# A change to a kernel

A Trainium2 kernel in raw Bass. Each change is traced through the code before it is run; then its result is given, and at the end why.

## The inputs

From the reference program:

~~~python
D_MODEL = 2048
BATCH = 1
SEQ = 512
DEPTH = 1
DEC_BATCH = 8
DEC_SEQ = 4
PAST_LEN = 2048
PAGE_SIZE = 128
MIX_WIDTH = D_MODEL
MLA_WIDTH = MIX_WIDTH // 2
CMLP_WIDTH = MIX_WIDTH - MLA_WIDTH
V_HEAD = 128
MLA_HEADS = MLA_WIDTH // V_HEAD
QK_NOPE = 128
QK_ROPE = 64
Q_RANK = 512
KV_RANK = 256
CHUNK = 128
CMLP_GW = 128
CMLP_GROUPS = CMLP_WIDTH // CMLP_GW
D_IN = Q_RANK + KV_RANK + QK_ROPE + 2 * CMLP_WIDTH
MEM_LEN = 256
MEM_HEADS = 4
MEM_HD = 128
MEM_INNER = MEM_HEADS * MEM_HD
D_FF = 4 * D_MODEL
Q_BLOCK = 128
ROPE_THETA = 10000.0
EPS = 1e-6
MLA_SCALE = (QK_NOPE + QK_ROPE) ** -0.5
kernel_name = 'hymba_mla_chunkmlp_decoder_step'
~~~

The reference program's inputs, by name, type and shape:

~~~text
x_prompt: float32 [1, 512, 2048]
x_sample: float32 [8, 4, 2048]
cache_kv_latent: float32 [1, 160, 128, 256]
cache_k_rope: float32 [1, 160, 128, 64]
cache_mem_k: float32 [1, 8, 256, 4, 128]
cache_mem_v: float32 [1, 8, 256, 4, 128]
page_table: int32 [8, 16]
mem_prompt: float32 [1, 256, 2048]
norm_mix_g: float32 [1, 2048]
w_in: float32 [1, 2048, 2880]
q_norm_g: float32 [1, 512]
w_q_up: float32 [1, 512, 1536]
kv_norm_g: float32 [1, 256]
w_uk: float32 [1, 256, 8, 128]
w_uv: float32 [1, 256, 8, 128]
v_norm_g: float32 [1, 1024]
w_spatial: float32 [1, 8, 128, 128]
b_spatial: float32 [1, 8, 128]
attn_out_g: float32 [1, 1024]
cmlp_out_g: float32 [1, 1024]
w_out: float32 [1, 2048, 2048]
norm_mem_g: float32 [1, 2048]
mem_in_g: float32 [1, 2048]
w_mem_q: float32 [1, 2048, 512]
w_mem_k: float32 [1, 2048, 512]
w_mem_v: float32 [1, 2048, 512]
w_mem_o: float32 [1, 512, 2048]
norm_ffn_g: float32 [1, 2048]
w_ffn_up: float32 [1, 2048, 8192]
w_ffn_down: float32 [1, 8192, 2048]
final_norm_g: float32 [2048]
~~~

## The kernel

This version passes the check below. Parts that the changes do not touch are left out, as marked.

~~~python
from contextlib import ExitStack
import concourse.bass as bass
from concourse import mybir
F32 = mybir.dt.float32
F32R = mybir.dt.float32r
I32 = mybir.dt.int32
ALU = mybir.AluOpType
ACT = mybir.ActivationFunctionType
AX = mybir.AxisListType.X
P = 128
D = 2048
KD = D // P
NP, NB, TS = 512, 8, 4
NS = NB * TS
TOK = NP + NS
HALF = TOK // 2
HEADS, ROPE, RT = 8, 64, 2
PAST, PAGE = 2048, 128
PAGES = PAST // PAGE
QUART = PAGES // 4
MEM, MH = 256, 4
MB = MEM // P
FFN_CHUNKS, CHUNK_TILES = 8, 8
EPS = 1e-6
MLA_SCALE = float((128 + ROPE) ** -0.5)
MEM_SCALE = float(128 ** -0.5)
PASSES = ((0, 0), (0, 1), (1, 0))
Z_Q, Z_KV, Z_PE, Z_V, Z_U, Z_TILES = 0, 4, 6, 7, 15, 23
U_IN, U_MEMK, U_MEMV = 0, 46, 54
U_QUP, U_KV, U_OUT, U_MEMQ, U_MEMO, U_FFN = 62, 68, 72, 104, 112, 120
UNITS = U_FFN + FFN_CHUNKS * 32
# ... lines 32 to 41 left out
GAINS = {}
# ... lines 43 to 48 left out
C_ID, C_ONE, C_COS, C_SIN = 0, 128, 256, 256 + TOK
C_CAUSAL = C_SIN + TOK
C_TRIL = C_CAUSAL + 128
C_BLOCK = C_TRIL + 128
C_NEW = C_BLOCK + NS
N_CONST = C_NEW + NB * NS
class Chain:
    def __init__(self, eng, sem):
        self.eng, self.sem, self.n, self.loop = eng, sem, 0, None
    def __call__(self, ins):
        ins.then_inc(self.sem, 1)
        self.n += 1
        self.eng.wait_ge(self.sem, self.n if self.loop is None else self.loop + self.n)
    def enter(self, i, per):
        self.base, self.per, self.n0 = self.n, per, self.n
        self.loop, self.n = i * per + self.base, 0
# ... lines 65 to 71 stand in the diff
        ARENA = 16512
        del arena
        at_end = [ARENA]
        def place(name, shape, dt, at):
            size = 4
            for s in shape[1:]:
                size *= s
            assert at % 32 == 0 and at + size <= 229344, (name, at, size)
            return nc.alloc_sbuf_tensor_at(name, shape, dt, offset=at)
        def fixed(name, shape, dt=F32):
            t = place(name, shape, dt, at_end[0])
            size = 4
            for s in shape[1:]:
                size *= s
            at_end[0] += (size + 31) // 32 * 32
            return t
        def sem(name):
            return ctx.enter_context(nc.semaphore(name))
        RAW = fixed("raw", [P, 4, 8, 128])
# ... lines 91 to 99 stand in the diff
        PES = fixed("k_rope_sample", [ROPE, NS])
        KNAT = fixed("latent_sample_rows", [NS, RT * 128])
        HM = fixed("head_max", [P, 4])
        HN = fixed("head_bias", [P, 4])
        HS = fixed("head_sum", [P, 4])
# ... lines 105 to 118 stand in the diff
        T = TOK * 4
        XG = place("xg", [P, 2, KD, TOK], F32R, TB)
        Z = place("z", [P, Z_TILES, TOK], F32, TB + 32 * T)
        X = place("x", [P, KD, TOK], F32, TB + 32 * T)
# ... lines 123 to 131 left out
        KVH = place("latent_split", [P, 2, RT, TOK], F32R, TB + 50176)
        PEH = place("k_rope_split", [P, 2, NP], F32R, TB + 58880)
        VT = place("v_rows", [P, 4, 1024], F32, TB)
        VTS = place("v_rows_sample", [NS, 1024], F32, TB + 16384)
        Q = place("q_heads", [P, 12, TOK], F32, TB + 60 * T)
# ... lines 137 to 143 stand in the diff
        VH = place("v_head_split", [P, 2, 4, 128], F32R, TB + 24576)
        NAT = place("page_rows", [P, PAGES, 256], F32, TB + 28672)
        PTH = []
        off = 45056
# ... lines 148 to 154 stand in the diff
        QM = place("mem_q", [P, MH, TOK], F32, TB + 48 * T)
        QMH = [place(f"mem_q_split{s}", [P, 2, NP], F32R, TB + 113152 + 4096 * s) for s in range(2)]
        PTM = place("mem_probs_t", [P, 2, MB, NP], F32R, TB + 121344)
        KMR = place("mem_k_raw", [P, MH, MEM], F32, TB + 129536)
# ... lines 159 to 161 left out
        CK = place("cache_k_sb", [P, NB, MH, MEM], F32, TB)
        CV = place("cache_v_sb", [P, NB, MB, 512], F32, TB + 32768)
# ... lines 164 to 167 left out
        PSUM = ctx.enter_context(nc.psum_tensor("psum", [P, 8, 512], F32))
        ident, ones = C[:, C_ID:C_ID + 128], C[:, C_ONE:C_ONE + 128]
        P_AT = (0, 128, 384, 768)
        ld_c, ld_g, ld_m, ld_sp, ld_uk, ld_uv, ld_x2, ld_mk, ld_ck, ld_pg = [
# ... lines 172 to 178 stand in the diff
        vch = sem("vector_steps")
        xg_hi, xg_lo = sem("split_hi"), sem("split_lo")
        sq, added, stat_sum, root, rstd = [sem(n) for n in "squared added squares_summed rooted rstd_ready".split()]
        eps_ok = sem("eps_ready")
        m_scaled, m_hi, m_lo = sem("mem_scaled"), sem("mem_hi"), sem("mem_lo")
        q_n, kv_n, pe_n, v_n = sem("q_normed"), sem("latent_normed"), sem("k_rope_ready"), sem("v_normed")
        gelu = sem("gelu_done")
        pj_hi, pj_lo = sem("proj_hi"), sem("proj_lo")
        tr, tr_out = sem("transposed"), sem("transposed_out")
# ... lines 188 to 200 stand in the diff
        msc, mnb, mex, mpn, mpt, mpth, mptl, mpv, mo = [
            sem(n) for n in ("mem_scored mem_bias_ready mem_exp mem_probs_ready mem_probs_t mem_probs_t_hi "
                             "mem_probs_t_lo mem_valued mem_head_out").split()]
        cs = sem("mem_sample_pe")
        cd = sem("mem_sample_dve")
        ca = sem("mem_sample_act")
        oh, olo = sem("mem_out_hi"), sem("mem_out_lo")
        fsq = sem("ffn_squared")
        ks_ok, half_used, sum_ok = sem("sample_latents_kept"), sem("unit_half_used"), sem("residual_squares_summed")
        h_lo = sem("ffn_hidden_lo")
# ... lines 211 to 249 stand in the diff
            sp.wait_ge(st_y, 64)
        @block.gpsimd
        def _(pool):
            pool.sem_inc(w_lo, 4)
            with pool.Fori(0, UNITS // 4) as i:
                for s in range(4):
                    pool.wait_ge(w_hi, i * 4 + (s + 1))
                    nc.gpsimd.tensor_tensor(HL[s % 2][:, 1, :, :], RAW[:, s, :, :], HL[s % 2][:, 0, :, :].bitcast(F32),
                                            ALU.subtract).then_inc(w_lo, 1)
# ... lines 259 to 264 stand in the diff
            act.dma_start(C[:, :], consts).then_inc(ld_c, 16)
            act.dma_start(MR[:, :, :], mem_t).then_inc(ld_m, 16)
            act.dma_start(PTAB[:, :], pages).then_inc(ld_pg, 16)
            act.dma_start(WT[:, :, :], w_sp_t).then_inc(ld_sp, 16)
            act.dma_start(W4[:, :, :], w_sp_4).then_inc(ld_sp, 16)
            act.dma_start(BS[:, :, :], b_sp).then_inc(ld_sp, 16)
            def hi(n):
                act.wait_ge(ld_w[n % 4], 16 * (n // 4 + 1))
                if n >= 2:
                    act.wait_ge(w_used, n - 1)
                nc.scalar.copy(HL[n % 2][:, 0, :, :], RAW[:, n % 4, :, :]).then_inc(w_hi, 1)
            def hi_loop(i, k, first, per=4):
                n = first + k
                act.wait_ge(ld_w[n % 4], (i * (per // 4) + (n // 4 + 1)) * 16)
                act.wait_ge(w_used, i * per + (n - 1))
                nc.scalar.copy(HL[n % 2][:, 0, :, :], RAW[:, n % 4, :, :]).then_inc(w_hi, 1)
            def square(name, k, src, w=TOK):
                if k == 0:
# ... lines 283 to 285 left out
                    nc.scalar.activation(ACC[:, 0:w], src, ACT.Square).then_inc(sq, 1)
# ... lines 287 to 291 left out
                nc.scalar.activation(TMP[k % 2][:, 0:w], src, ACT.Square).then_inc(sq, 1)
            def sqrt(name, dst, bank, width, w, free):
# ... lines 294 to 296 left out
                if w == TOK:
                    src = PSUM[:, bank:bank + 2, 0:HALF]
                    out = dst[:, :].rearrange("p (a n) -> p a n", a=2)
                else:
                    src, out = PSUM[:, bank, 0:w], dst[:, 0:w]
                nc.scalar.activation(out, src, ACT.Sqrt, bias=EPSC[:, 0:1], scale=1.0 / width).then_inc(root, 1)
            act.wait_ge(ld_g, 16)
            for k in range(KD):
                act.wait_ge(ld_x[k // 4], 16)
                nc.scalar.activation(XG[:, 0, k, :], X[:, k, :], ACT.Copy, scale=G[:, k:k + 1]).then_inc(xg_hi, 1)
# ... lines 307 to 358 left out
            def proj_hi(dst, src, ready, value):
                act.wait_ge(ready, value)
                nc.scalar.copy(dst, src).then_inc(pj_hi, 1)
# ... lines 362 to 369 left out
            act.dma_start(kv_t, Z[:, Z_KV:Z_KV + RT, :]).then_inc(st_out, 16)
            act.dma_start(pe_t, Z[0:ROPE, Z_PE, :]).then_inc(st_out, 16)
# ... lines 372 to 377 left out
            act.dma_start(WUK[:, :, :], w_uk_t).then_inc(ld_uk, 16)
# ... lines 379 to 393 left out
            sqrt("c", RX, 6, 1024, TOK, [(kv_n, 2)])
            for n in range(66, 72):
                hi(n)
            act.wait_ge(qabs_out, 2)
# ... lines 398 to 406 stand in the diff
                        last = nc.scalar.activation(PR[:, P_AT[qb]:P_AT[qb] + n], PSUM[:, qb, 0:n], ACT.Exp,
# ... lines 408 to 425 stand in the diff
                square("a", k, Q[:, k, :])
            sqrt("a", RX, 6, 1024, TOK, [(c_n, 8)])
            hi(74)
            for k in range(8):
                act.wait_ge(a_n, k + 1)
                nc.scalar.copy(XG[:, 0, 8 + k, :], Q[:, k, :]).then_inc(a_hi, 1)
            act.wait_ge(a_lo, 16)
            act.dma_start(X[:, :, :], x_t).then_inc(ld_x2, 16)
# ... lines 434 to 442 left out
            def split_hi(name, first):
                for k in range(KD):
                    act.wait_ge(w_used, first)
                    act.wait_ge(t_out, {"x2": G_MEMQ, "x3": G_FFN}[name])
                    nc.scalar.activation(XG[:, 0, k, :], X[:, k, :], ACT.Copy,
                                         scale=G[:, GAINS[name] + k:GAINS[name] + k + 1]).then_inc(xg_hi, 1)
            split_hi("x2", U_MEMQ)
            act.wait_ge(ld_mk, 32)
            nc.scalar.copy(KMH[:, 0, :, :], KMR[:, :, :]).then_inc(kmh, 1)
            hi(106)
            nc.scalar.copy(VMH[:, 0, :, :], VMR[:, :, :]).then_inc(kmh, 1)
# ... lines 454 to 460 left out
            for h in range(MH):
# ... lines 462 to 464 left out
                nc.scalar.copy(QMH[h % 2][:, 0, :], QM[:, h, 0:NP]).then_inc(qmh, 1)
                act.wait_ge(mnb, h + 1)
                for qb in range(4):
                    last = nc.scalar.activation(PM[:, qb, :], PSUM[:, qb, 0:MEM], ACT.Exp, bias=HN[:, qb:qb + 1],
                                                scale=MEM_SCALE, accum_out=HS[:, qb:qb + 1])
                last.then_inc(mex, 1)
                for mb in range(MB):
                    act.wait_ge(mpt, 2 * h + mb + 1)
                    nc.scalar.copy(PTM[:, 0, mb, :], PSUM[:, 4 + mb, :]).then_inc(mpth, 1)
            act.wait_ge(cd, 3)
            nc.scalar.activation(PMS[:, 0:256], PMS[:, 0:256], ACT.Exp, scale=MEM_SCALE).then_inc(ca, 1)
            for k in range(MH):
                act.wait_ge(cd, 6)
                nc.scalar.copy(OMH[:, 0, k, :], QM[:, k, :]).then_inc(oh, 1)
# ... lines 479 to 507 left out
        def _(dve):
            step = Chain(dve, vch)
            tt, ts, stt = nc.vector.tensor_tensor, nc.vector.tensor_scalar, nc.vector.scalar_tensor_tensor
# ... lines 511 to 564 left out
            def rope(t):
# ... lines 566 to 653 left out
            for j in range(2, 12):
                q_out(j)
                if j == 5:
                    invert("c", RX)
                    for k in range(8):
                        g = GAINS["c"] + k
                        stt(Z[:, Z_U + k, :], Z[:, Z_U + k, :], G[:, g:g + 1], RX[:, :], ALU.mult, ALU.mult)\
                            .then_inc(c_n, 1)
            dve.wait_ge(t_out, G_QUP + 12)
            dve.wait_ge(st_out, 48)
            for h in range(4):
                dve.wait_ge(sc, h + 1)
                g = G_KV + h
                nc.vector.tensor_copy(KK[:, h, :], PSUM[:, 2 * (g % 2), :]).then_inc(t_out, 1)
            for j in range(2):
                rope(Q[:, 8 + j, :]).then_inc(q_ready, 1)
                dve.wait_ge(q_ready, j + 1)
            for kb in range(4):
                dve.wait_ge(sc, 5 + kb)
                g = G_KV + 4 + kb
                nc.vector.tensor_copy(VV[:, kb, 0:512], PSUM[:, 2 * (g % 2), :]).then_inc(t_out, 1)
            for j in range(2, 4):
                rope(Q[:, 8 + j, :]).then_inc(q_ready, 1)
                dve.wait_ge(q_ready, j + 1)
            for h in range(4, 8):
                dve.wait_ge(sc, 9 + h - 4)
                g = G_KV + 8 + h - 4
                nc.vector.tensor_copy(KK[:, h, :], PSUM[:, 2 * (g % 2), :]).then_inc(t_out, 1)
            for kb in range(4):
                dve.wait_ge(sc, 13 + kb)
# ... lines 684 to 690 left out
            for h in range(HEADS):
                src = Q[ROPE * (h % 2):ROPE * (h % 2) + ROPE, 8 + h // 2, NP:TOK].rearrange("p (b t) -> p b t", b=NB)
                last = nc.vector.tensor_copy(QRS[:, :, h, :], src)
            step(last)
            nc.vector.memset(PTH[3][:, 0, 0:128].bitcast(F32), 0.0)
            step(nc.vector.memset(PTH[3][:, 1, 0:128].bitcast(F32), 0.0))
            dve.wait_ge(qabs_out, 2)
            dve.wait_ge(t_out, G_KV + 16)
            def stage_qk(h, pair, hp, link):
                r = slice(ROPE * hp, ROPE * hp + ROPE)
# ... lines 701 to 781 stand in the diff
                tt(XG[:, 1, k, :], Z[:, Z_U + k, :], XG[:, 0, k, :].bitcast(F32), ALU.subtract).then_inc(a_lo, 1)
            dve.wait_ge(uvs, 1)
            nc.vector.tensor_copy(Q[:, 0:HEADS, NP:TOK], PSUM[:, 4, 0:HEADS * NS].rearrange("p (h s) -> p h s", h=HEADS))\
                .then_inc(uvs_out, 1)
            accumulate("a")
            invert("a", RX)
            for k in range(8):
                g = GAINS["a"] + k
                stt(Q[:, k, :], Q[:, k, :], G[:, g:g + 1], RX[:, :], ALU.mult, ALU.mult).then_inc(a_n, 1)
            for k in range(8):
                dve.wait_ge(a_hi, 9 + k)
                tt(XG[:, 1, 8 + k, :], Q[:, k, :], XG[:, 0, 8 + k, :].bitcast(F32), ALU.subtract).then_inc(a_lo, 1)
            def residual_loop(first_g, done, units_per_pair, trips, tiles=2):
                with dve.Fori(0, trips) as i:
                    step.enter(i, 2 * tiles)
                    for k in range(tiles):
# ... lines 798 to 801 left out
                        tt(x2, x2, banks(g), ALU.add).then_inc(t_out, 1)
# ... lines 803 to 812 left out
            dve.sem_inc(sum_ok, 1)
            split_lo("x2", 16)
            dve.wait_ge(kmh, 1)
            tt(KMH[:, 1, :, :], KMR[:, :, :], KMH[:, 0, :, :].bitcast(F32), ALU.subtract).then_inc(kml, 1)
            dve.wait_ge(kmh, 2)
            tt(VMH[:, 1, :, :], VMR[:, :, :], VMH[:, 0, :, :].bitcast(F32), ALU.subtract).then_inc(kml, 1)
            invert("x2", RX)
            for h in range(MH):
                g = G_MEMQ + h
                dve.wait_ge(w_used, U_MEMQ + 2 * h + 2)
                tt(two(QM[:, h, :]), banks(g), two(RX[:, :]), ALU.mult).then_inc(t_out, 1)
            for h in range(MH):
# ... lines 825 to 829 left out
                ts(HN[:, :], HM[:, :], -MEM_SCALE, None, ALU.mult).then_inc(mnb, 1)
# ... lines 831 to 846 left out
            ts(MDG[:, 0:128], ident, MQ[:, 0:1], None, ALU.mult).then_inc(cd, 1)
# ... lines 848 to 853 left out
            tt(MXM[:, 256:384], PMS[:, 0:128], PMS[:, 128:256], ALU.add).then_inc(cd, 1)
# ... lines 855 to 860 left out
            nc.vector.tensor_copy(QM[:, :, NP:TOK].rearrange("p h (b t) -> p h b t", b=NB),
                                  PSUM[:, 5, 0:128].rearrange("p (b h t) -> p h b t", b=NB, h=MH)).then_inc(cd, 1)
            for k in range(MH):
                dve.wait_ge(oh, k + 1)
                tt(OMH[:, 1, k, :], QM[:, k, :], OMH[:, 0, k, :].bitcast(F32), ALU.subtract).then_inc(olo, 1)
            step(nc.vector.memset(ACC[:, :], 0.0))
            residual_loop(G_MEMO, ((half_used, 7), (w_used, U_MEMO + 1)), 1, 8)
            dve.sem_inc(sum_ok, 1)
            split_lo("x3", 32)
            invert("x3", RX)
            with dve.Fori(0, FFN_CHUNKS) as c:
                with dve.Fori(0, CHUNK_TILES // 2) as p:
                    for t in range(2):
# ... lines 874 to 877 left out
                        stt(two(TMP[0][:, :]), banks(g), 0.0, two(RX[:, :]), ALU.max, ALU.mult).then_inc(t_out, 1)
# ... lines 879 to 881 left out
                        ts(hh, hs, 1.0, None, ALU.mult).then_inc(h_lo, 1)
                        dve.wait_ge(h_lo, j * 2 + 1)
                        tt(H[:, 1, bass.ds(p * 2 + t, 1), :], hs, hh.bitcast(F32), ALU.subtract).then_inc(h_lo, 1)
                with dve.Fori(0, 4) as p:
                    for t in range(4):
                        g = G_FFN + CHUNK_TILES + t
                        xs = X[:, bass.ds(p * 4 + t, 1), :].rearrange("p a (b n) -> p (a b) n", b=2)
                        dve.wait_ge(w_used, c * 32 + p * 4 + (U_FFN + 16 + t + 1))
                        tt(xs, xs, banks(g), ALU.add).then_inc(t_out, 1)
            accumulate("x4")
            invert("x4", RX)
            for k in range(KD):
                g = GAINS["x4"] + k
                stt(X[:, k, :], X[:, k, :], G[:, g:g + 1], RX[:, :], ALU.mult, ALU.mult).then_inc(y_ok, 1)
# ... lines 896 to 904 stand in the diff
                    for half in range(2):
                        last = mm(PSUM[:, s + half, 0:HALF], HL[slot][:, wp, blk, :],
                                  src[:, xp, k, HALF * half:HALF * (half + 1)],
                                  start=start and n == 0, stop=stop and n == 2)
                return last
            def wide_tile(g, n, i=None, per=0, tiles=0, ready=None):
# ... lines 911 to 914 left out
                for half in range(2):
                    pe.wait_ge(w_lo, n + half + 5 if i is None else i * per + (n + half + 5))
# ... lines 917 to 946 left out
            def mem_k(h):
                g = G_MEMK + h
                pe.wait_ge(t_out, g - 1)
                for half in range(2):
                    n = U_MEMK + 2 * h + half
                    pe.wait_ge(w_lo, n + 5)
# ... lines 953 to 1015 left out
            for j in range(12):
                g, n = G_QUP + j, U_QUP + j // 2
                pe.wait_ge(t_out, g - 1)
                if j % 2 == 0:
                    pe.wait_ge(w_lo, n + 5)
# ... lines 1021 to 1027 left out
            for group in range(2):
                n = U_KV + 2 * group
                pe.wait_ge(w_lo, n + 5)
                for h in range(4):
# ... lines 1032 to 1037 left out
                    last.then_inc(sc, 1)
                pe.wait_ge(sc, 8 * group + 4)
                pe.sem_inc(w_used, 1)
                pe.wait_ge(w_lo, n + 6)
                for kb in range(4):
                    g = G_KV + 8 * group + 4 + kb
                    pe.wait_ge(t_out, g - 1)
                    for k in range(RT):
                        for n3, (wp, xp) in enumerate(PASSES):
                            last = mm(PSUM[:, 2 * (g % 2), :], KVH[:, xp, k, 128 * kb:128 * kb + 128],
                                      HL[(n + 1) % 2][:, wp, 4 * k:4 * k + 4, :],
                                      start=k == 0 and n3 == 0, stop=k == RT - 1 and n3 == 2)
                    last.then_inc(sc, 1)
                pe.wait_ge(sc, 8 * group + 8)
                pe.sem_inc(w_used, 1)
            pe.wait_ge(ld_uk, 16)
            pe.wait_ge(t_out, G_KV)
            for r in range(RT):
                for h in range(HEADS):
                    last = mm(PSUM[:, 4 + r, NS * h:NS * h + NS], WUK[:, h, 128 * r:128 * r + 128], Q[:, h, NP:TOK],
                              start=True, stop=True)
# ... lines 1059 to 1114 stand in the diff
                        for n3, (vp, pp) in enumerate(PASSES):
# ... lines 1116 to 1125 stand in the diff
                for r in range(RT):
                    last = mm(PSUM[:, 4, NS * h:NS * h + NS], WUV[:, r, 128 * h:128 * h + 128], OL[:, r, h, :],
                              start=r == 0, stop=r == RT - 1)
            last.then_inc(uvs, 1)
            pe.wait_ge(h_out, HEADS + 1)
            sum_squares("a", 6)
            wide_tile(G_OUT, U_OUT, ready=(a_lo, 0))
            wide_tile(G_OUT + 1, U_OUT + 2)
# ... lines 1134 to 1178 left out
            nc.tensor.transpose(PSUM[:, 4, 0:128], MXM[:, 0:128], ident).then_inc(cs, 1)
            pe.wait_ge(cd, 2)
            mm(PSUM[:, 4, 128:256], ones, MDG[:, 0:128], start=True, stop=True).then_inc(cs, 1)
            pe.wait_ge(cd, 4)
            mm(PSUM[:, 4, 256:384], ones, MXM[:, 256:384], start=True, stop=True).then_inc(cs, 1)
# ... lines 1184 to 1228 left out
def kernel(x_prompt, x_sample, cache_kv_latent, cache_k_rope, cache_mem_k, cache_mem_v, page_table, mem_prompt,
# ... lines 1230 to 1265 left out
    w_stream = np.concatenate(stream, 0)
# ... lines 1267 to 1270 left out
    gains = np.concatenate([a(g).reshape(-1, P) for g in (norm_mix_g, q_norm_g, kv_norm_g, v_norm_g, attn_out_g,
                                                          cmlp_out_g, norm_mem_g, mem_in_g, norm_ffn_g,
                                                          final_norm_g)], 0).T
    consts = np.zeros((P, N_CONST), np.float32)
    consts[:, C_ID:C_ID + 128] = np.eye(P)
    consts[:, C_ONE:C_ONE + 128] = 1.0
    half = ROPE // 2
    pos = np.concatenate([np.arange(NP), np.tile(PAST + np.arange(TS), NB)]).astype(np.float32)
    inv = np.float32(10000.0) ** (-np.arange(half, dtype=np.float32) / np.float32(half))
    ang = pos[None, :] * inv.astype(np.float32)[:, None]
    cos, sin = np.cos(ang).astype(np.float32), np.sin(ang).astype(np.float32)
    consts[:, C_COS:C_COS + TOK] = np.concatenate([cos] * 4, 0)
    consts[:, C_SIN:C_SIN + TOK] = np.concatenate([-sin, sin, -sin, sin], 0)
    r = np.arange(P)
    consts[:, C_CAUSAL:C_CAUSAL + 128] = np.where(r[None, :] <= r[:, None], 0.0, -3e38)
# ... lines 1286 to 1295 stand in the diff
    wsp = a(w_spatial)[0]
    ins = {
        "w_stream": w_stream,
        "x_t": columns(x_all),
        "mem_t": columns(a(mem_prompt)[0]),
        "gains": gains,
        "consts": consts,
        "w_sp_t": wsp.transpose(2, 0, 1),
        "w_sp_4": np.tile(wsp[:, :TS, :TS].transpose(2, 0, 1), (NB, 1, NB)),
# ... lines 1305 to 1312 stand in the diff
        "mem_v_p": a(cache_mem_v)[0].reshape(NB, MB, P, MH * P).transpose(2, 0, 1, 3),
    }
    nc = bacc.Bacc("TRN2", target_bir_lowering=False, num_devices=1)
    arrays, args = {}, []
    for name, v in ins.items():
        v = np.ascontiguousarray(v)
        arrays[f"in_{name}"] = v
        args.append(nc.dram_tensor(f"in_{name}", v.shape, mybir.dt.from_np(v.dtype), kind="ExternalInput").ap())
    for i, shape in enumerate(_OUTS):
# ... lines 1322 to 1325 left out
    def rows(t):
# ... lines 1327 to 1334 left out
~~~

## The check

Each version is built for the chip and then run in the instruction-level simulator with its race detector on. The run must end, and the outputs must be finite and agree with the reference within bounds. A version can fail by a data race, a semaphore race, a deadlock, NaN or inf, wrong values, a read of memory that it has not written, or a refusal by the build. The simulator fills memory that was never written with NaN and refuses most reads of bytes that still belong to an earlier tile.

## Change 1, to the kernel above

~~~diff
--- before.py
+++ after.py
@@ -65,7 +65,7 @@
     def leave(self, trips):
         assert self.n == self.per, (self.n, self.per)
         self.loop, self.n = None, self.base + trips * self.per
-def trunk(nc, w_stream, x_t, mem_t, gains, consts, w_sp_t, w_sp_4, b_sp, w_uk_t, w_uv_p, pool_t, rope_t, pool_n,
+def trunk(nc, w_stream, x_t, mem_t, gains, consts, w_sp_t, w_sp_4, b_sp, w_uk_t, w_uv_p, pool_t, pool_n,
           pages, mem_k_t, mem_v_p, y_t, kv_t, pe_t, mk_t, mv_p, cv_t):
     with ExitStack() as ctx:
         arena = ctx.enter_context(nc.sbuf_tensor("arena", [P, 53200], F32))
@@ -91,9 +91,12 @@
         HL = [fixed(f"hl{s}", [P, 2, 8, 128], F32R) for s in range(2)]
         C = fixed("consts_sb", [P, N_CONST])
         G = fixed("gains_sb", [P, N_GAINS])
+        S_AT = at_end[0]
         RX = fixed("rstd_x", [P, TOK])
         TMP = [fixed(f"square{s}", [P, TOK]) for s in range(2)]
         ACC = fixed("square_sum", [P, TOK])
+        S = place("sample_scores", [NS, PAST + NS], F32, S_AT)
+        assert S_AT + (PAST + NS) * 4 <= at_end[0]
         QAS = fixed("q_abs_sample", [P, RT, NB, HEADS, TS])
         QRS = fixed("q_rope_sample", [ROPE, NB, HEADS, TS])
         KS = fixed("latent_sample", [P, RT, NS])
@@ -105,14 +108,13 @@
         HR = fixed("head_rsum", [P, 4])
         QA = fixed("q_abs_batch", [P, RT, NS])
         QR = fixed("q_rope_batch", [ROPE, NS])
-        MX = fixed("sample_max", [P, NS])
-        MQ = fixed("sample_max_col", [P, 1])
-        DG = fixed("sample_max_diag", [NS, NS])
-        MBC = fixed("sample_max_row", [P, NS])
-        SN = fixed("new_scores", [NS, NS])
-        PN = fixed("new_probs", [NS, NS])
-        SS = fixed("sample_sum", [P, NS])
-        RS = fixed("sample_rsum", [P, NS])
+        SMX = fixed("sample_quarter_max", [NS, 8])
+        SM = fixed("sample_max", [NS, 1])
+        SB = fixed("sample_bias", [NS, 1])
+        SS = fixed("sample_sum", [NS, 1])
+        SR = fixed("sample_rsum", [NS, 1])
+        PNT = fixed("new_probs_t", [NS, NS])
+        MQ = fixed("mem_sample_max_col", [P, 1])
         EPSC = fixed("eps", [P, 1])
         PTAB = fixed("page_ids", [1, NB * PAGES], I32)
         TB = at_end[0]
@@ -137,7 +139,8 @@
         KK = place("k_heads", [P, HEADS, NP], F32, TB + 63552)
         VV = place("v_heads", [P, 4, 1024], F32, TB + 79936)
         PR = place("probs", [P, 1280], F32, TB + 96320)
-        KT = place("page_cols", [P, 2, QUART, 384], F32, TB)
+        KT = [place(f"page_cols{q}", [P, QUART, 384], F32, at)
+              for q, at in enumerate((TB, TB + 6144, ARENA, ARENA + 6144))]
         QH = place("q_head_split", [P, 2, NP], F32R, TB + 12288)
         QRH = place("q_rope_head_split", [P, 2, NP], F32R, TB + 16384)
         KH = place("k_head_split", [P, 2, NP], F32R, TB + 20480)
@@ -148,7 +151,8 @@
         for kb, w in enumerate((512, 384, 256, 256)):
             PTH.append(place(f"probs_t{kb}", [P, 2, w], F32R, TB + off))
             off += 8 * w
-        PS = place("sample_probs", [P, PAGES, NS], F32, TB + 56320)
+        PST = place("sample_probs_t", [P, PAGES, NS], F32, TB + 56320)
+        SO = place("sample_latent_rows", [NS, RT * 128], F32, ARENA + 12288)
         WUK = place("w_uk_sb", [P, HEADS, 256], F32, TB + 55 * T)
         WUV = place("w_uv_sb", [P, RT, 1024], F32, TB + 55 * T)
         OL = place("latent_out_sample", [P, RT, HEADS, NS], F32, TB + 55 * T + 8192)
@@ -172,7 +176,7 @@
             sem(f"loaded_{n}") for n in "consts gains mem spatial w_uk w_uv x_again mem_kv mem_cache page_ids".split()]
         ld_x = [sem(f"loaded_x{c}") for c in range(4)]
         ld_w = [sem(f"loaded_unit_slot{s}") for s in range(4)]
-        ld_kt = [sem(f"loaded_page_cols{s}") for s in range(2)]
+        ld_kt = [sem(f"loaded_page_cols{q}") for q in range(4)]
         ld_nat = sem("loaded_page_rows")
         w_hi, w_lo, w_used = sem("unit_hi"), sem("unit_lo"), sem("unit_used")
         t_out = sem("tile_evacuated")
@@ -188,13 +192,14 @@
         mix, mix_out, mask_ok = sem("mixed"), sem("mixed_out"), sem("spatial_masked")
         q_ready, qabs, qabs_out = sem("q_ready"), sem("q_abs_done"), sem("q_abs_out")
         c_n = sem("c_normed")
-        stg, sc, nb, ex, pn = [sem(n) for n in
-                               "head_staged head_scored head_bias_ready head_exp head_probs_ready".split()]
+        stg_qk, stg_v, sc, nb, ex, pn = [
+            sem(n) for n in ("head_qk_staged head_v_staged head_scored head_bias_ready head_exp "
+                             "head_probs_ready").split()]
         pt, pt_hi, pt_lo, pv, h_out = [sem(n) for n in "probs_t probs_t_hi probs_t_lo head_valued head_out".split()]
-        qst, sn, kt_used, smx, mxt, dg, bc, ssub, sex, ssum, pvs, ol = [
-            sem(n) for n in ("sample_q_staged sample_scored page_cols_used sample_max_ready sample_max_t "
-                             "sample_diag sample_max_bc sample_shifted sample_exp sample_sum_ready sample_valued "
-                             "sample_out").split()]
+        qst, kt_used, s_max, s_out, sn, s_bias, sex, s_t, pst, pvs, s_rows, s_cols, ol = [
+            sem(n) for n in ("sample_q_staged quarter_scored quarter_max quarter_out new_keys_scored "
+                             "sample_bias_ready sample_exp sample_probs_transposed sample_probs_t_ready sample_valued "
+                             "sample_rows_ready sample_cols_done sample_out").split()]
         uvs, uvs_out = sem("sample_heads_done"), sem("sample_heads_out")
         a_n, a_hi, a_lo = sem("a_normed"), sem("merge_hi"), sem("merge_lo")
         kmh, kml, qmh, qml = sem("mem_kv_hi"), sem("mem_kv_lo"), sem("mem_q_hi"), sem("mem_q_lo")
@@ -211,39 +216,44 @@
         y_ok = sem("y_ready")
         st_out, st_y, st_mk = sem("stored_small"), sem("stored_y"), sem("stored_mem_kv")
         block = ctx.enter_context(nc.Block())
-        FIRST_UNITS = U_OUT + 4
         @block.sync
         def _(sp):
+            def load_unit(n, s, after):
+                sp.wait_ge(w_lo, after)
+                sp.dma_start(RAW[:, s, :, :], w_stream[bass.ds(n, 1), :, :, :].rearrange("a p b n -> (a p) b n"))\
+                    .then_inc(ld_w[s], 16)
             def load_units(first, n):
                 with sp.Fori(0, n // 4) as i:
                     for s in range(4):
-                        sp.wait_ge(w_lo, i * 4 + (first + s - 4 + 1 + 4))
-                        sp.dma_start(RAW[:, s, :, :], w_stream[bass.ds(i * 4 + (first + s), 1), :, :, :]
-                                     .rearrange("a p b n -> (a p) b n")).then_inc(ld_w[s], 16)
-            load_units(0, FIRST_UNITS)
+                        load_unit(i * 4 + (first + s), s, i * 4 + (first + s + 1))
+            load_units(0, U_OUT)
+            for s in range(2):
+                load_unit(U_OUT + s, s, U_OUT + s + 1)
             sp.wait_ge(ld_pg, 16)
             sp.wait_ge(w_used, U_KV)
+            sp.wait_ge(w_lo, U_OUT + 2 + 4)
             def page_ids(b, first):
                 return [sp.value_load(PTAB[0:1, bass.ds(b * PAGES + first + g, 1)], min_val=0,
                                       max_val=pool_n.shape[0] - 1) for g in range(QUART)]
             with sp.Fori(0, NB) as b:
                 for q in range(4):
-                    if q == 2:
-                        for first in range(0, PAGES, QUART):
-                            ids = page_ids(b, first)
-                            if first == 0:
-                                sp.wait_ge(pvs, b + 1)
-                            for g, pid in enumerate(ids):
-                                sp.dma_start(NAT[:, first + g, :], pool_n[bass.ds(pid, 1), :, :]
-                                             .rearrange("a p n -> (a p) n")).then_inc(ld_nat, 16)
                     ids = page_ids(b, q * QUART)
                     sp.wait_ge(kt_used, b * 4 + (q + 1))
                     for g, pid in enumerate(ids):
-                        sp.dma_start(KT[:, q % 2, g, 0:256], pool_t[bass.ds(pid, 1), :, :]
-                                     .rearrange("a p n -> (a p) n")).then_inc(ld_kt[q % 2], 16)
-                        sp.dma_start(KT[0:ROPE, q % 2, g, 256:384], rope_t[bass.ds(pid, 1), :, :]
-                                     .rearrange("a p n -> (a p) n")).then_inc(ld_kt[q % 2], 16)
-            load_units(FIRST_UNITS, UNITS - FIRST_UNITS)
+                        sp.dma_start(KT[q][:, g, :], pool_t[bass.ds(pid, 1), :, :].rearrange("a p n -> (a p) n"))\
+                            .then_inc(ld_kt[q], 16)
+                for first in range(0, PAGES, QUART):
+                    ids = page_ids(b, first)
+                    if first == 0:
+                        sp.wait_ge(pvs, b + 1)
+                    for g, pid in enumerate(ids):
+                        sp.dma_start(NAT[:, first + g, :], pool_n[bass.ds(pid, 1), :, :]
+                                     .rearrange("a p n -> (a p) n")).then_inc(ld_nat, 16)
+            sp.wait_ge(kt_used, 4 * NB + 4)
+            load_unit(U_OUT + 2, 2, U_OUT + 3)
+            sp.wait_ge(s_cols, NB)
+            load_unit(U_OUT + 3, 3, U_OUT + 4)
+            load_units(U_OUT + 4, UNITS - U_OUT - 4)
             for c in range(4):
                 sp.wait_ge(y_ok, 4 * c + 4)
                 sp.dma_start(y_t[:, 4 * c:4 * c + 4, :], X[:, 4 * c:4 * c + 4, :]).then_inc(st_y, 16)
@@ -259,6 +269,7 @@
         @block.scalar
         def _(act):
             act.sem_inc(fsq, 1)
+            act.sem_inc(pst, 1)
             act.dma_start(G[:, :], gains).then_inc(ld_g, 16)
             for c in range(4):
                 act.dma_start(X[:, 4 * c:4 * c + 4, :], x_t[:, 4 * c:4 * c + 4, :]).then_inc(ld_x[c], 16)
@@ -398,9 +409,14 @@
             act.dma_start(WUV[:, :, :], w_uv_p).then_inc(ld_uv, 16)
             hi(72)
             hi(73)
+            act.wait_ge(c_n, 8)
             with act.Fori(0, HEADS // 2) as i:
                 for hp in range(2):
                     h = i * 2 + hp
+                    def quarter_out(q):
+                        act.wait_ge(kt_used, h * 4 + (q + 5))
+                        nc.scalar.copy(S[:, 512 * q:512 * q + 512], PSUM[0:NS, 4 + q % 2, :]).then_inc(s_out, 1)
+                    quarter_out(0)
                     act.wait_ge(nb, h + 1)
                     for qb in range(4):
                         n = (qb + 1) * 128
@@ -408,18 +424,24 @@
                                                     bias=HN[:, qb:qb + 1], scale=MLA_SCALE,
                                                     accum_out=HS[:, qb:qb + 1])
                     last.then_inc(ex, 1)
+                    for q in range(1, 4):
+                        quarter_out(q)
                     for kb in range(4):
                         w = NP - 128 * kb
                         act.wait_ge(pt, h * 4 + (kb + 1))
                         lo = 0 if kb < 3 else 128
                         nc.scalar.copy(PTH[kb][:, 0, lo:lo + w], PSUM[:, kb, 128 * kb:NP]).then_inc(pt_hi, 1)
-                    act.wait_ge(ssub, h + 1)
-                    nc.scalar.activation(PS[:, :, :], PS[:, :, :], ACT.Exp, scale=MLA_SCALE).then_inc(sex, 1)
-                    nc.scalar.activation(PN[:, :], PN[:, :], ACT.Exp, scale=MLA_SCALE).then_inc(sex, 1)
+                    act.wait_ge(s_bias, h + 1)
+                    act.wait_ge(s_out, h * 4 + 4)
+                    nc.scalar.activation(S[:, :], S[:, :], ACT.Exp, bias=SB[:, :], scale=MLA_SCALE,
+                                         accum_out=SS[:, :]).then_inc(sex, 1)
+                    act.wait_ge(s_t, h + 1)
+                    nc.scalar.copy(PST[:, :, :], PSUM[:, 4, :].rearrange("p (g q) -> p g q", g=PAGES))
+                    nc.scalar.copy(PNT[:, :], PSUM[0:NS, 5, 0:NS]).then_inc(pst, 1)
             for k in range(8):
                 if k == 0:
                     act.wait_ge(c_n, 8)
-                    act.wait_ge(pvs, NB + 1)
+                    act.wait_ge(s_cols, NB)
                 nc.scalar.copy(XG[:, 0, k, :], Z[:, Z_U + k, :]).then_inc(a_hi, 1)
             act.wait_ge(uvs_out, 1)
             for k in range(8):
@@ -701,81 +723,80 @@
                 sq_, sr = Q[:, bass.ds(h, 1), 0:NP], Q[r, bass.ds(pair + 8, 1), 0:NP]
                 sk = KK[:, bass.ds(h, 1), :]
                 for dst, src in ((QH[:, 0:1, :], sq_), (QRH[r, 0:1, :], sr), (KH[:, 0:1, :], sk)):
-                    link(ts(dst, src, 1.0, None, ALU.mult))
+                    last = ts(dst, src, 1.0, None, ALU.mult)
+                link(last)
                 for dst, hi_part, src in ((QH[:, 1:2, :], QH[:, 0:1, :], sq_), (QRH[r, 1:2, :], QRH[r, 0:1, :], sr),
                                           (KH[:, 1:2, :], KH[:, 0:1, :], sk)):
-                    link(tt(dst, src, hi_part.bitcast(F32), ALU.subtract))
+                    last = tt(dst, src, hi_part.bitcast(F32), ALU.subtract)
+                last.then_inc(stg_qk, 1)
             def stage_v(h, link):
                 src = VV[:, :, bass.ds(h * 128, 128)]
                 link(ts(VH[:, 0, :, :], src, 1.0, None, ALU.mult))
                 return tt(VH[:, 1, :, :], src, VH[:, 0, :, :].bitcast(F32), ALU.subtract)
+            def stage_sample(b):
+                ts(QA[:, :, :], QAS[:, :, bass.ds(b, 1), :, :].rearrange("p r a h t -> p r (a h t)"), 1.0, None,
+                   ALU.mult)
+                ts(QR[:, :], QRS[:, bass.ds(b, 1), :, :].rearrange("p a h t -> p (a h t)"), 1.0, None,
+                   ALU.mult).then_inc(qst, 1)
             stage_qk(0, 0, 0, step)
-            stage_v(0, step).then_inc(stg, 1)
+            stage_sample(0)
+            stage_v(0, step).then_inc(stg_v, 1)
             causal = C[:, C_CAUSAL:C_CAUSAL + 128]
-            def sample_out(b):
-                dve.wait_ge(pvs, b + 2)
-                step(nc.vector.reciprocal(RS[:, :], PSUM[:, 7, 0:NS]))
-                for r in range(RT):
-                    last = tt(OL[:, r, :, bass.ds(b * TS, TS)],
-                              PSUM[:, 7, 64 + 32 * r:96 + 32 * r].rearrange("p (h t) -> p h t", h=HEADS),
-                              RS[:, :].rearrange("p (h t) -> p h t", h=HEADS), ALU.mult)
-                last.then_inc(ol, 1)
-            PER = 44
+            PER = 18
             with dve.Fori(0, HEADS // 2) as i:
                 step.enter(i, PER)
                 for hp in range(2):
                     h = i * 2 + hp
-                    dve.wait_ge(sn, h + 1)
-                    ts(QA[:, :, :], QAS[:, :, bass.ds(h, 1), :, :].rearrange("p r a h t -> p r (a h t)"), 1.0, None,
-                       ALU.mult)
-                    ts(QR[:, :], QRS[:, bass.ds(h, 1), :, :].rearrange("p a h t -> p (a h t)"), 1.0, None,
-                       ALU.mult).then_inc(qst, 1)
+                    nxt, pair = (h + 1, i) if hp == 0 else ((h + 1) % HEADS, (i + 1) % (HEADS // 2))
+                    def quarter_max(q):
+                        dve.wait_ge(s_out, h * 4 + (q + 1))
+                        nc.vector.reduce_max(SMX[:, q:q + 1], S[:, 512 * q:512 * q + 512], AX).then_inc(s_max, 1)
                     dve.wait_ge(sc, h + 17)
                     for qb in range(4):
                         d = PSUM[:, qb, 128 * qb:128 * qb + 128]
-                        step(tt(d, d, causal, ALU.add))
+                        last = tt(d, d, causal, ALU.add)
+                    step(last)
                     for qb in range(4):
-                        step(nc.vector.reduce_max(HM[:, qb:qb + 1], PSUM[:, qb, 0:128 * (qb + 1)], AX))
+                        last = nc.vector.reduce_max(HM[:, qb:qb + 1], PSUM[:, qb, 0:128 * (qb + 1)], AX)
+                    step(last)
                     ts(HN[:, :], HM[:, :], -MLA_SCALE, None, ALU.mult).then_inc(nb, 1)
-                    nxt, pair = (h + 1, i) if hp == 0 else ((h + 1) % HEADS, (i + 1) % (HEADS // 2))
+                    quarter_max(0)
                     stage_qk(nxt, pair, 1 - hp, step)
-                    if hp == 1:
-                        sample_out(i * 2)
-                    dve.wait_ge(sn, h + 2)
-                    step(nc.vector.tensor_reduce(MX[:, :], PSUM[:, 4, :].rearrange("p (g q) -> p q g", g=PAGES), AX,
-                                                 ALU.max))
-                    step(tt(SN[:, :], PSUM[0:NS, 5, 0:NS],
-                            C[0:NS, bass.ds(h * NS + C_NEW, NS)], ALU.add))
-                    tt(MX[0:NS, :], MX[0:NS, :], SN[:, :], ALU.max).then_inc(smx, 1)
+                    quarter_max(1)
                     dve.wait_ge(ex, h + 1)
                     step(nc.vector.reciprocal(HR[:, :], HS[:, :]))
                     for qb in range(4):
                         p_ = PR[:, P_AT[qb]:P_AT[qb] + 128 * (qb + 1)]
                         last = ts(p_, p_, HR[:, qb:qb + 1], None, ALU.mult)
                     last.then_inc(pn, 1)
-                    dve.wait_ge(mxt, h + 1)
-                    step(nc.vector.reduce_max(MQ[0:NS, :], PSUM[0:NS, 5, 128:256], AX))
-                    ts(DG[:, :], C[0:NS, C_ID:C_ID + NS], MQ[0:NS, 0:1], None, ALU.mult).then_inc(dg, 1)
+                    quarter_max(2)
+                    quarter_max(3)
+                    dve.wait_ge(sn, h + 1)
+                    step(tt(S[:, PAST:PAST + NS], PSUM[0:NS, 7, 256:256 + NS], C[0:NS, bass.ds(h * NS + C_NEW, NS)],
+                            ALU.add))
+                    dve.wait_ge(s_max, h * 4 + 4)
+                    step(nc.vector.reduce_max(SMX[:, 4:5], S[:, PAST:PAST + NS], AX))
+                    step(nc.vector.reduce_max(SM[:, :], SMX[:, 0:5], AX))
+                    ts(SB[:, :], SM[:, :], -MLA_SCALE, None, ALU.mult).then_inc(s_bias, 1)
+                    stage_sample(nxt)
                     for kb in range(4):
                         dve.wait_ge(pt_hi, h * 4 + (kb + 1))
                         lo = 0 if kb < 3 else 128
                         w = NP - 128 * kb
                         tt(PTH[kb][:, 1, lo:lo + w], PSUM[:, kb, 128 * kb:NP],
                            PTH[kb][:, 0, lo:lo + w].bitcast(F32), ALU.subtract).then_inc(pt_lo, 1)
-                    dve.wait_ge(bc, h + 1)
-                    step(nc.vector.tensor_copy(MBC[:, :], PSUM[:, 5, 256:288]))
-                    dve.wait_ge(pvs, h + 1)
-                    tt(PS[:, :, :], PSUM[:, 4, :].rearrange("p (g q) -> p g q", g=PAGES),
-                       MBC[:, :].rearrange("p (a q) -> p a q", a=1).to_broadcast([P, PAGES, NS]), ALU.subtract)
-                    tt(PN[:, :], SN[:, :], MBC[0:NS, :], ALU.subtract).then_inc(ssub, 1)
                     dve.wait_ge(pv, h + 1)
                     ts(Q[:, bass.ds(h, 1), 0:NP], PSUM[:, 6:7, :], 1.0, None, ALU.mult).then_inc(h_out, 1)
-                    stage_v(nxt, step).then_inc(stg, 1)
-                    dve.wait_ge(sex, h * 2 + 2)
-                    step(nc.vector.tensor_reduce(SS[:, :], PS[:, :, :].rearrange("p g q -> p q g"), AX, ALU.add))
-                    tt(SS[0:NS, :], SS[0:NS, :], PN[:, :], ALU.add).then_inc(ssum, 1)
-                    if hp == 1:
-                        sample_out(i * 2 + 1)
+                    stage_v(nxt, step).then_inc(stg_v, 1)
+                    dve.wait_ge(pvs, h + 2)
+                    step(nc.vector.reciprocal(SR[:, :], SS[:, :]))
+                    ts(SO[:, :], PSUM[0:NS, 7, 0:256], SR[:, :], None, ALU.mult).then_inc(s_rows, 1)
+                    dve.wait_ge(s_cols, h + 1)
+                    for r in range(RT):
+                        last = ts(OL[:, r, :, bass.ds(h * TS, TS)],
+                                  PSUM[:, 7, 320 + 32 * r:352 + 32 * r].rearrange("p (h t) -> p h t", h=HEADS),
+                                  1.0, None, ALU.mult)
+                    last.then_inc(ol, 1)
                 step.leave(HEADS // 2)
             for k in range(8):
                 dve.wait_ge(a_hi, k + 1)
@@ -896,9 +917,8 @@
         @block.tensor
         def _(pe):
             mm = nc.tensor.matmul
-            pe.sem_inc(kt_used, 2)
+            pe.sem_inc(kt_used, 4)
             pe.sem_inc(pvs, 1)
-            pe.sem_inc(sn, 1)
             def tile_block(g, slot, blk, src, k, start, stop):
                 s = 2 * (g % 2)
                 for n, (wp, xp) in enumerate(PASSES):
@@ -1059,56 +1079,44 @@
                 last.then_inc(qabs, 1)
             pe.wait_ge(qabs_out, 2)
             pe.wait_ge(t_out, G_KV + 16)
-            def sample_values(b):
-                pe.wait_ge(sex, b * 2 + 2)
-                pe.wait_ge(ssum, b + 1)
-                pe.wait_ge(ol, b + 1)
-                mm(PSUM[:, 7, 0:NS], ones, SS[:, :], start=True, stop=True)
-                pe.wait_ge(ld_nat, (b + 1) * (16 * PAGES))
-                for r in range(RT):
-                    dst = PSUM[:, 7, 64 + 32 * r:96 + 32 * r]
-                    for g in range(PAGES):
-                        mm(dst, NAT[:, g, 128 * r:128 * r + 128], PS[:, g, :], start=g == 0, stop=False)
-                    last = mm(dst, KNAT[:, 128 * r:128 * r + 128], PN[:, :], start=False, stop=True)
-                last.then_inc(pvs, 1)
+            def head_scores(hp, h1):
+                rows = slice(ROPE * hp, ROPE * hp + ROPE)
+                pe.wait_ge(stg_qk, h1)
+                for qb in range(4):
+                    w = max(256, 128 * (qb + 1))
+                    for n3, (qp, kp) in enumerate(PASSES):
+                        mm(PSUM[:, qb, 0:w], QH[:, qp, 128 * qb:128 * qb + 128], KH[:, kp, 0:w], start=n3 == 0,
+                           stop=False)
+                    for n3, (qp, kp) in enumerate(PASSES):
+                        last = mm(PSUM[:, qb, 0:w], QRH[rows, qp, 128 * qb:128 * qb + 128], PEH[rows, kp, 0:w],
+                                  start=False, stop=n3 == 2)
+                last.then_inc(sc, 1)
+            head_scores(0, 1)
             with pe.Fori(0, HEADS // 2) as i:
                 for hp in range(2):
                     h = i * 2 + hp
-                    rows = slice(ROPE * hp, ROPE * hp + ROPE)
-                    pe.wait_ge(stg, h + 1)
-                    pe.wait_ge(pt_lo, h * 4 + 1)
-                    for qb in range(4):
-                        w = max(256, 128 * (qb + 1))
-                        for n3, (qp, kp) in enumerate(PASSES):
-                            mm(PSUM[:, qb, 0:w], QH[:, qp, 128 * qb:128 * qb + 128], KH[:, kp, 0:w], start=n3 == 0,
-                               stop=False)
-                        for n3, (qp, kp) in enumerate(PASSES):
-                            last = mm(PSUM[:, qb, 0:w], QRH[rows, qp, 128 * qb:128 * qb + 128], PEH[rows, kp, 0:w],
-                                      start=False, stop=n3 == 2)
-                    last.then_inc(sc, 1)
-                    if hp == 1:
-                        sample_values(i * 2)
                     pe.wait_ge(qst, h + 1)
+                    pe.wait_ge(pst, h + 1)
                     for q in range(4):
-                        pe.wait_ge(ld_kt[q % 2], (h * 2 + (q // 2 + 1)) * (2 * 16 * QUART))
-                        for g in range(QUART):
-                            dst = PSUM[:, 4, NS * (QUART * q + g):NS * (QUART * q + g) + NS]
-                            for r in range(RT):
-                                mm(dst, KT[:, q % 2, g, 128 * r:128 * r + 128], QA[:, r, :], start=r == 0, stop=False)
-                            last = mm(dst, KT[0:ROPE, q % 2, g, 256:384], QR[:, :], start=False, stop=True)
-                        last.then_inc(kt_used, 1)
+                        pe.wait_ge(ld_kt[q], (h + 1) * (16 * QUART))
+                        if q >= 2:
+                            pe.wait_ge(s_out, h * 4 + (q - 1))
+                        dst = PSUM[0:NS, 4 + q % 2, :]
+                        for r in range(RT):
+                            mm(dst, QA[:, r, :], KT[q][:, :, 128 * r:128 * r + 128], start=r == 0, stop=False)
+                        mm(dst, QR[:, :], KT[q][0:ROPE, :, 256:384], start=False, stop=True).then_inc(kt_used, 1)
+                    pe.wait_ge(ol, h + 1)
                     for r in range(RT):
-                        mm(PSUM[0:NS, 5, 0:NS], KS[:, r, :], QA[:, r, :], start=r == 0, stop=False)
-                    mm(PSUM[0:NS, 5, 0:NS], PES[:, :], QR[:, :], start=False, stop=True).then_inc(sn, 1)
+                        mm(PSUM[0:NS, 7, 256:256 + NS], QA[:, r, :], KS[:, r, :], start=r == 0, stop=False)
+                    mm(PSUM[0:NS, 7, 256:256 + NS], QR[:, :], PES[:, :], start=False, stop=True).then_inc(sn, 1)
                     pe.wait_ge(pn, h + 1)
                     for kb in range(4):
                         for qb in range(kb, 4):
                             last = nc.tensor.transpose(PSUM[:, kb, 128 * qb:128 * qb + 128],
                                                        PR[:, P_AT[qb] + 128 * kb:P_AT[qb] + 128 * kb + 128], ident)
                         last.then_inc(pt, 1)
-                    pe.wait_ge(smx, h + 1)
-                    nc.tensor.transpose(PSUM[0:NS, 5, 128:256], MX[:, :], ident).then_inc(mxt, 1)
                     pe.wait_ge(h_out, h + 1)
+                    pe.wait_ge(stg_v, h + 1)
                     for kb in range(4):
                         pe.wait_ge(pt_lo, h * 4 + (kb + 2))
                         q0 = min(128 * kb, 256)
@@ -1116,10 +1124,23 @@
                             last = mm(PSUM[:, 6, q0:NP], VH[:, vp, kb, :], PTH[kb][:, pp, :],
                                       start=kb == 0 and n3 == 0, stop=kb == 3 and n3 == 2)
                     last.then_inc(pv, 1)
-                    pe.wait_ge(dg, h + 1)
-                    mm(PSUM[:, 5, 256:288], ones[0:NS, :], DG[:, :], start=True, stop=True).then_inc(bc, 1)
-                    if hp == 1:
-                        sample_values(i * 2 + 1)
+                    pe.wait_ge(sex, h + 1)
+                    mm(PSUM[0:NS, 5, 0:NS], S[:, PAST:PAST + NS], ident[0:NS, 0:NS], start=True, stop=True)
+                    for g in range(PAGES):
+                        last = nc.tensor.transpose(PSUM[:, 4, NS * g:NS * g + NS], S[:, 128 * g:128 * g + 128],
+                                                   ident[0:NS, 0:NS])
+                    last.then_inc(s_t, 1)
+                    pe.wait_ge(pst, h + 2)
+                    pe.wait_ge(ld_nat, (h + 1) * (16 * PAGES))
+                    for g in range(PAGES):
+                        mm(PSUM[0:NS, 7, 0:256], PST[:, g, :], NAT[:, g, :], start=g == 0, stop=False)
+                    mm(PSUM[0:NS, 7, 0:256], PNT[:, :], KNAT[:, :], start=False, stop=True).then_inc(pvs, 1)
+                    head_scores(1 - hp, h + 2)
+                    pe.wait_ge(s_rows, h + 1)
+                    for r in range(RT):
+                        last = mm(PSUM[:, 7, 320 + 32 * r:352 + 32 * r], SO[:, 128 * r:128 * r + 128],
+                                  ident[0:NS, 0:NS], start=True, stop=True)
+                    last.then_inc(s_cols, 1)
             pe.wait_ge(ld_uv, 16)
             pe.wait_ge(ol, NB + 1)
             for h in range(HEADS):
@@ -1286,10 +1307,10 @@
     consts[:, C_TRIL:C_TRIL + 128] = r[:, None] <= r[None, :]
     s = np.arange(NS)
     consts[:NS, C_BLOCK:C_BLOCK + NS] = (s[:, None] // TS == s[None, :] // TS) & (s[:, None] % TS <= s[None, :] % TS)
-    new = np.full((NS, NB, HEADS, TS), -3e38, np.float32)
+    new = np.full((HEADS, TS, NB, NS), -3e38, np.float32)
     for b in range(NB):
         for k in range(TS):
-            new[b * TS + k, b, :, k:] = 0.0
+            new[:, k:, b, b * TS + k] = 0.0
     consts[:NS, C_NEW:C_NEW + NB * NS] = new.reshape(NS, -1)
     lat, rope = a(cache_kv_latent)[0], a(cache_k_rope)[0]
     n_pool = lat.shape[0]
@@ -1305,8 +1326,8 @@
         "b_sp": np.broadcast_to(a(b_spatial)[0][None], (P, 8, P)),
         "w_uk_t": uk.transpose(2, 1, 0),
         "w_uv_p": uv.reshape(RT, P, HEADS * P).transpose(1, 0, 2),
-        "pool_t": lat.reshape(n_pool, PAGE, RT, P).transpose(0, 3, 2, 1).reshape(n_pool, P, RT * PAGE),
-        "rope_t": rope.transpose(0, 2, 1),
+        "pool_t": np.concatenate([lat.reshape(n_pool, PAGE, RT, P).transpose(0, 3, 2, 1).reshape(n_pool, P, -1),
+                                  np.concatenate([rope.transpose(0, 2, 1)] * 2, 1)], 2),
         "pool_n": lat,
         "pages": a(page_table).astype(np.int32).reshape(1, -1),
         "mem_k_t": a(cache_mem_k)[0].transpose(3, 0, 2, 1),
~~~

### Trace

1. The hunks, in order.
- `trunk` and `ins`: `rope_t` is folded into `pool_t`.
- SBUF: `S` [32, 2080] is laid over `RX`, `TMP`, `ACC`. `SMX, SM, SB, SS, SR, PNT` replace `MX, DG, MBC, SN, PN, RS` and the old `SS`.
- `KT` becomes four tiles, two at `TB` and two over `RAW`. `PS` becomes `PST`, and `SO` is placed over `RAW`.
- Semaphores: `ld_kt` x4, `stg_qk`/`stg_v`, and 13 sample semaphores.
- SP: unit loads are reordered around the page loop, with 4 `KT` quarters then `NAT`.
- ACT: `quarter_out`, one exp over `S`, and the `PST`/`PNT` copies.
- DVE: fewer chain steps, `PER = 18`, quarter maxima, `SO`, `OL`.
- PE: `head_scores` one head ahead; banks 4/5 hold quarters, bank 7 holds new keys, values and columns.
- Host: `new` becomes query-major.

2. Space and names. `RX, TMP0, TMP1, ACC` take 4*2176 = 8704 bytes and `S` needs 8320, so the assert holds. Removed fixed tiles are 7*128+32 = 928 bytes; new ones are 5*32+128+32 = 320. `TB` falls. A `KT` tile is 4*384*4 = 6144 bytes, so `KT[2]` and `KT[3]` cover RAW bytes 0..12288 (slots 0, 1, 2) and `SO` covers 12288..13312 (slot 3). Semaphore names count 6 and 13, matching the unpacks. Net growth is 4 semaphores.

3. Does `KT[2]` overwrite live RAW data? Units 72 and 73 go to slots 0 and 1. SP then waits `w_lo >= U_OUT + 2 + 4` = 78; with the 4 preset by Pool, that means unit 73 has been read by Pool, and Pool waited `w_hi`, so ACT has read it. Slots 2 and 3 held 70 and 71, also done. ACT reaches `hi(73)` needing `w_used >= 72`, met by the KV groups (68..71), none of which needs a page. Closed.

4. Later unit loads. `kt_used >= 36` is 4 preset plus 32 quarters, then unit 74 enters slot 2. Unit 75 waits `s_cols >= 8`, the last read of `SO`. `load_units(76, 300)` runs 75 trips; unit 76 waits `w_lo >= 77`, the old formula (first+s+1), and slot 76%4 = 0. The first call is 72/4 = 18 trips. ACT asks for 74 only after the loop. No cycle.

5. Page loads. Quarter q of b waits `kt_used >= 4b+q+1`: b=0 passes on the preset; b=1, q=0 needs 5, PE's quarter 0 of head 0; b=7, q=3 needs 32, quarter 3 of head 6. Four DMAs give 64 per head on `ld_kt[q]`, and PE waits `(h+1)*64`. A later batch cannot fill the count, since it is issued only after PE consumed the earlier one. `NAT` waits `pvs >= b+1`, likewise. SP places NAT b before KT b+1, while PE needs KT b then NAT b, so the order agrees.

6. Is `S` free when ACT first writes it? `quarter_out(0)` needs `kt_used >= 5`, hence PE past `qst >= 1`, which DVE raises after the ropes and the `c` normalisation; ACT also waits `c_n >= 8`. After the loop `square("a")` reuses `ACC`/`TMP` only after `s_cols >= 8` and `uvs_out`. Closed.

7. Head 0 cycle test.
- PE scores the head (`sc` 17), then q0 and q1. q2 waits `s_out >= 1`, which ACT gives before waiting `nb`. q3 waits `s_out >= 2`.
- ACT gets `nb` from DVE, which needs only `sc >= 17`; it then does exp, `ex`, `quarter_out(1)`.
- DVE: `quarter_max(0)`, `stage_qk`, `quarter_max(1)`, `ex`, `pn`, quarters 2 and 3, `sn`, `s_bias`.
- PE's `sn` needs `ol >= 1`. The old code also waited `ol >= b+1` at b=0, and its end wait is `NB+1`, so a preset in the left-out lines is implied by the counts. `h_out` is alike.
- ACT: `pt` copies, `s_bias`, exp, `sex`. PE: `pv`, `s_t`; ACT `pst` 2 (1 preset); PE waits `pst >= 2`, then `pvs` 2; `head_scores` waits `stg_qk >= 2`, raised mid-trip. `s_rows`, `s_cols`, `ol` close.
Head 3 and head 7 shift by h; head 7 reaches `stg_qk` 9 with `nxt` = 0. No cycle.

8. Chain count per head: causal, max, `stage_qk`, `HR`, `S` new keys, `SMX[4]`, `SM`, `stage_v`, `SR` = 9, twice 18. `SM` reads `SMX[0:4]` after `s_max >= 4h+4`. The grouped `link(last)` covers three instructions, none reading another's output; the Trainium skill's VectorE page says an unsynchronised same-engine read-after-write is unsafe and that its queue is strict FIFO. Here a completion wait on the last stands before the readers. The kept `QRS` copies end in `step(last)` in the same form.

9. Bank hazards, since the PSUM page forbids two engines in one bank and quadrant.
- Bank 4: q2 waits out q0; transposes wait `sex`, after all `s_out`; next q0 waits `pst >= h+2`, the `PNT` copy issued after the `PST` copy on FIFO ACT.
- Bank 5: q3 is out before `sex`, same closing.
- Bank 7: DVE's new-key read precedes `s_bias`, hence `sex`, hence the value matmuls; `SO` read precedes `s_rows`; `OL` read precedes `ol`, which the next `sn` group waits.
- Bank 7 at head 0: ACT's `sqrt("c", ... 6 ...)` reads 6 and 7, ahead of `hi(72)`, which leads to `w_lo` 78 and the pages. Closed.
- Banks 0-3: `head_scores(h+1)` comes after PE waited `pt_lo >= 4h+5`, the last DVE read; the dropped `pt_lo` wait is thus covered.
`first_mm` groups in bank 7 run one after another, never interleaved, so clearing bits costs nothing.

10. Buffer reuse.
- `QA`/`QR` are rewritten after `sn`, the last PE read.
- `QH`/`KH` are rewritten after `sc`; `VH` after `pv`.
- `S` exp in place comes after `s_bias`, when all maxima are read. The next `quarter_out(0)` needs PE's next q0, after the transposes. `S[:, PAST:]` is rewritten after the next `sn`.
- `SS` is read after `pvs`; the next exp waits the next `s_bias`.
- `SO` is rewritten after `s_cols` of the previous head.

11. Does the extra ninth `head_scores` race with `XG`? ACT writes `XG` from `TB` after `s_cols >= 8`, which PE raises after that matmul group; the TensorE page states matmuls finish in program order. DVE's last `stage_v` into `VH` precedes `s_rows` 8. Closed.

12. Shapes and values. `QA[:, r, :]` [128, 32] against `KT[q]` [128, 4, 128] gives [32, 512]; the kept KV matmul uses the same 3-D moving form. `S` column 512q+128g+pos transposes to `PST[pos, page, query]`, matching `NAT`. New keys give [query, key]; `new[:, k:, b, 4b+k] = 0` allows t >= k, rows h*4+t match `QA`'s `(a h t)`. `PNT` is [key, query] against `KNAT`. Dividing rows by `SS` follows the accumulated exp. Columns 320..384 return to [latent, query] for `OL`. `pool_t` is 256+128 = 384 wide on 128 partitions, fully written. Values agree.

13. No fault was met on the printed lines. The riskiest access is `KT[2]`, `KT[3]` and `SO` over `RAW`, closed by `sp.wait_ge(w_lo, U_OUT + 2 + 4)` before and `kt_used`/`s_cols` after. What remains is left-out lines, namely presets and any use of removed names. The forecast is a pass.

Verdict before the run: it passes the check (chance of passing: 86 in 100).

### Result

The version passed the check.

## Why change 1 passed

A near version failed with a data race:

~~~text
PsumBankConflict: PSUM bank conflict (core 0): Activation READ(psum) and the earlier DVE READ(psum) both use PSUM bank 4, partitions 0-31, and nothing orders them: the earlier instruction is DVE instruction #309 and engine Activation is only synchronized with DVE instructions through #297.
Prior Instruction I-2524 : DVE TensorReduce wait:S[quarter_scored]>=R[DVE_tmp_2521] out=[dt.float32@sample_quarter_max_70_set:[[8, 32], [1, 1]]] in=[dt.float32@psum_set+2048:[[4096, 32], [1, 512]]] op=AluOpType.max axis=AxisListType.X  update:S[quarter_max]++1
[cut]
~~~

From that version to this one (the hunks that bear on the fault; 8 others are left out):

~~~diff
--- before.py
+++ after.py
@@ -749,6 +750,6 @@
                     nxt, pair = (h + 1, i) if hp == 0 else ((h + 1) % HEADS, (i + 1) % (HEADS // 2))
                     def quarter_max(q):
-                        dve.wait_ge(kt_used, h * 4 + (q + 5))
-                        nc.vector.reduce_max(SMX[:, q:q + 1], PSUM[0:NS, 4 + q % 2, :], AX).then_inc(s_max, 1)
+                        dve.wait_ge(s_out, h * 4 + (q + 1))
+                        nc.vector.reduce_max(SMX[:, q:q + 1], S[:, 512 * q:512 * q + 512], AX).then_inc(s_max, 1)
                     dve.wait_ge(sc, h + 17)
                     for qb in range(4):
@@ -1101,9 +1102,9 @@
                         if q >= 2:
                             pe.wait_ge(s_out, h * 4 + (q - 1))
-                            pe.wait_ge(s_max, h * 4 + (q - 1))
                         dst = PSUM[0:NS, 4 + q % 2, :]
                         for r in range(RT):
                             mm(dst, QA[:, r, :], KT[q][:, :, 128 * r:128 * r + 128], start=r == 0, stop=False)
                         mm(dst, QR[:, :], KT[q][0:ROPE, :, 256:384], start=False, stop=True).then_inc(kt_used, 1)
+                    pe.wait_ge(ol, h + 1)
                     for r in range(RT):
                         mm(PSUM[0:NS, 7, 256:256 + NS], QA[:, r, :], KS[:, r, :], start=r == 0, stop=False)
~~~

The easiest place to break is the quarter scores in banks 4 and 5. ACT copies each quarter out, and DVE needs its maximum. The rule comes from the message and the PSUM page: two engines may not access one bank and quadrant unordered, even when both only read.

In the near version `quarter_max` waited on `kt_used` and read `PSUM[0:NS, 4 + q % 2, :]`. `quarter_out` waits on the same `kt_used` value before reading the same bank, and no wait ordered the two reads. The message names the DVE reduce: it waits on `quarter_scored`, reads `psum_set+2048` (bank 4) and increments `quarter_max`. The ACT instruction is cut off, so its being a `quarter_out` copy is likely, not shown.

Here `dve.wait_ge(s_out, h * 4 + (q + 1))` precedes a read of `S[:, 512 * q:512 * q + 512]` in SBUF. ACT is the only reader of the quarters in PSUM. PE therefore needs only `pe.wait_ge(s_out, h * 4 + (q - 1))` before reusing a bank, and its `s_max` wait could go. DVE still waits `s_max` before `SM`, and the exp over `S` waits `s_bias`, so no maximum reads overwritten scores.

On a chip. No chip run of this version is shown, and a pass in the simulator leaves that open.

The trace in hindsight. The forecast was right. Step 9 decided it: bank 4's q2 "waits out q0" and the transposes wait `sex`. It never says that DVE takes the quarter maxima from `S` instead of PSUM, which is the point the near version got wrong. Step 8 credits the VectorE page with "its queue is strict FIFO"; that statement stands on the TensorE and PSUM pages. Recounted and right: 18 chain steps, 8704 against 8320 bytes, 928 against 320, 4 added semaphores, 75 trips, `w_lo` 78, `kt_used` 36. Step 7's presets of `ol` and `h_out`, and step 9's use of `pt_lo`, rest on left-out lines. The pass settles those for the simulator.

To carry over. When a change lets a second engine use a score tile that another engine is copying out of PSUM, check every reader of that bank, reads against reads included; a shared wait on the producer does not order the two readers.
